# A change to a kernel

A Trainium2 kernel in raw Bass. Each change is traced through the code before it is run; then its result is given, and at the end why.

## The inputs

From the reference program:

~~~python
D_MODEL = 1024
BATCH = 1
SEQ = 1024
DEPTH = 1
HEAD = 64
RMS_EPS = 1e-6
A_WIDTH = D_MODEL
A_HEADS = A_WIDTH // HEAD
DECAY_LORA = 64
ICL_LORA = 64
GATE_LORA = 128
VRES_LORA = 32
A_COLS = 3 * A_WIDTH + DECAY_LORA + ICL_LORA + GATE_LORA
A_SPLITS = (A_WIDTH, 2 * A_WIDTH, 3 * A_WIDTH, 3 * A_WIDTH + DECAY_LORA, 3 * A_WIDTH + DECAY_LORA + ICL_LORA)
GN_EPS = 64e-5
DILATION_GROUPS = ((128, 1), (512, 4), (2048, 16))
B_HEADS_PER_GROUP = 4
B_HEADS = B_HEADS_PER_GROUP * len(DILATION_GROUPS)
B_WIDTH = B_HEADS * HEAD
B_OUT = B_HEADS_PER_GROUP * HEAD
B_COLS = 3 * B_WIDTH
DIL_BLOCK = 128
ROPE_THETA = 10000.0
C_WIDTH = D_MODEL
C_GROUPS = 8
C_CHUNK = 128
C_COLS = 2 * C_WIDTH
LN_EPS = 1e-5
N_BRANCHES = 3
GATE_COLS = N_BRANCHES * D_MODEL
IN_COLS = A_COLS + B_COLS + C_COLS + GATE_COLS
IN_SPLITS = (A_COLS, A_COLS + B_COLS, A_COLS + B_COLS + C_COLS)
N_GROUPS = 4
EXPERTS_PER_GROUP = 8
N_EXPERTS = N_GROUPS * EXPERTS_PER_GROUP
TOP_K = 2
~~~

The reference program's inputs, by name, type and shape:

~~~text
x: float32 [1, 1024, 1024]
norm_mix: float32 [1, 1024]
w_in: float32 [1, 1024, 10752]
mu_a: float32 [1, 3328]
w_decay0: float32 [1, 1024]
w_decay2: float32 [1, 64, 1024]
a0: float32 [1, 1024]
a2: float32 [1, 64, 1024]
g2: float32 [1, 128, 1024]
k_k: float32 [1, 1024]
k_a: float32 [1, 1024]
r_k: float32 [1, 16, 64]
lnx_w: float32 [1, 1024]
lnx_b: float32 [1, 1024]
vres_mu: float32 [0, 32]
vres_w1: float32 [0, 1024, 32]
vres_w2: float32 [0, 32, 1024]
vres_b: float32 [0, 1024]
sgu_ln_w: float32 [1, 1024]
sgu_ln_b: float32 [1, 1024]
sgu_ws: float32 [1, 8, 128, 128]
sgu_bs: float32 [1, 8, 128]
gate_b: float32 [1, 3, 1024]
w_pa: float32 [1, 1024, 1024]
w_pb: float32 [1, 256, 1024]
w_pc: float32 [1, 1024, 1024]
w_out: float32 [1, 1024, 1024]
norm_ffn: float32 [1, 1024]
router_grp: float32 [1, 1024, 4]
router_grp_b: float32 [1, 4]
router_exp: float32 [1, 1024, 32]
router_exp_b: float32 [1, 32]
moe_w1: float32 [1, 32, 1024, 512]
moe_w3: float32 [1, 32, 1024, 512]
moe_w2: float32 [1, 32, 512, 1024]
norm_final: float32 [1024]
~~~

## The kernel

This version passes the check below. Parts that the changes do not touch are left out, as marked.

~~~python
from contextlib import ExitStack
import concourse.bass as bass
from concourse import mybir
import numpy as np
F32 = mybir.dt.float32
I32 = mybir.dt.int32
U32 = mybir.dt.uint32
ALU = mybir.AluOpType
ACT = mybir.ActivationFunctionType
AX = mybir.AxisListType
ds = bass.ds
P = 128
T = 1024
D = 1024
KT = D // P
NT = T // P
HALF = 512
HEAD = 64
A_WIDTH = D
PAIRS = A_WIDTH // P
CH = 64
NCH = T // CH
QC = 4
NQ = NCH // QC
# ... lines 25 to 40 left out
N_EXPERTS = N_GROUPS * PER_GROUP
FF = D // 2
SLOTS = P
MAX_EXTRA = 2 * T // SLOTS - 1
# ... lines 45 to 51 left out
N_ROWS = _n
W0, A0, K_K, K_A, R_K, LNX_W, LNX_B, MU_R, MU_K, MU_V = range(10)
N_PAIR = 10
# ... lines 55 to 62 left out
LEVELS = 6
def constants():
    c = {}
    p = np.arange(P)
    row, col = np.meshgrid(p, p, indexing="ij")
    same = row // CH == col // CH
# ... lines 69 to 79 stand in the diff
    ang = (np.arange(T, dtype=np.float32)[None] * inv[:, None]).astype(np.float32)
    cos, sin = np.cos(ang), np.sin(ang)
    c["rope_cos"] = np.concatenate([cos] * 4)
# ... lines 83 to 99 left out
        self.sem, self.names, self.lead, self.seen = sem, names, lead, 0
    def start(self, engine):
        engine.sem_inc(self.sem, self.lead * len(self.names))
    def mark(self, name):
        assert self.names[self.seen % len(self.names)] == name, (name, self.names[self.seen % len(self.names)])
        self.seen += 1
        return self.sem
    def after(self, name, i=0):
        return (i + self.lead) * len(self.names) + self.names.index(name) + 1
class Kit:
    def __init__(self, nc, tag, ctx):
        self.nc, self.tag, self.ctx = nc, tag, ctx
    def sb(self, name, shape, dt=F32):
        return self.ctx.enter_context(self.nc.sbuf_tensor(f"{self.tag}_{name}", shape, dt))
    def ps(self, name, shape, dt=F32):
        return self.ctx.enter_context(self.nc.psum_tensor(f"{self.tag}_{name}", shape, dt))
    def sem(self, name):
        return self.ctx.enter_context(self.nc.semaphore(f"{self.tag}_{name}"))
    def steps(self, name, names, lead=1):
        return Steps(self.sem(name), names, lead)
def weight_columns(w, col, n):
    return w[:, ds(col, n)].rearrange("(k p) n -> p k n", p=P)
def phase_norm(nc, x, table_rows, ident_d, hT, table, ident):
    with ExitStack() as ctx:
# ... lines 124 to 127 left out
        rows = k.sb("rows", [N_ROWS, P])
# ... lines 129 to 137 left out
        V = k.steps("dve", ["mean", "rstd", "scaled", "hT"], 2)
# ... lines 139 to 162 left out
                    act.wait_ge(V.sem, V.after("mean", n))
# ... lines 164 to 176 left out
                    dve.wait_ge(A.sem, A.after("root", n))
# ... lines 178 to 181 left out
                    dve.wait_ge(M.sem, M.after("turned", n))
# ... lines 183 to 186 left out
        def _(pe):
# ... lines 188 to 191 left out
            with pe.Fori(0, NT // 2) as i:
                for u in range(2):
                    n = 2 * i + u
                    pe.wait_ge(V.sem, V.after("scaled", n))
                    for kt in range(KT):
                        mm = pe.transpose(pt[u][:, kt, :], xn[u][:, kt * P:(kt + 1) * P], ident[:, :])
                    mm.then_inc(M.mark("turned"), 1)
def phase_rwkv(nc, w_in, w_decay2, a2, g2, cd, hT, table, ident, ya_d, z_channel, z_token):
# ... lines 200 to 206 stand in the diff
        lo = k.sb("lo", [P, 2, T])
        lom = k.sb("lom", [P, 2])
        wt = k.sb("wt", [P, 3, KT, P])
        lw = k.sb("lw", [P, 3, P])
        prm = k.sb("prm", [P, N_PAIR])
        omp = k.sb("omp", [P, N_PAIR])
        r, kx, v, icl, cs, pw, pinv, kk, sq, rn = (
            k.sb(n, [P, T]) for n in ("r", "k", "v", "icl", "cs", "pw", "pinv", "kk", "sq", "rn"))
        sig = pinv
# ... lines 216 to 230 stand in the diff
        pp = k.ps("pp", [P, 8, HALF])
        y_stored = k.sem("y_stored")
        side_w_in = [k.sem(f"side_w_in{u}") for u in range(2)]
        side_mm = k.sem("side_mm")
        side_out = k.sem("side_out")
        side_stored = [k.sem(f"side_stored{u}") for u in range(2)]
        const_in = k.sem("const_in")
        lora_w_in = k.sem("lora_w_in")
        w_in_s = k.sem("w_in_s")
        cleared = k.sem("cleared")
# ... lines 241 to 257 stand in the diff
        def chunked(ap):
            return ap.rearrange("p (c t) -> p c t", t=CH)
        def bank2(b):
# ... lines 261 to 278 stand in the diff
                sp.dma_start(lw[0:64, 0, :], w_decay2[:, ds(p * P, P)]).then_inc(w_in_s, 16)
                sp.dma_start(lw[64:128, 1, :], a2[:, ds(p * P, P)]).then_inc(w_in_s, 16)
                sp.dma_start(lw[:, 2, :], g2[:, ds(p * P, P)]).then_inc(w_in_s, 16)
# ... lines 282 to 314 left out
            with sp.Fori(0, PAIRS - 1) as p:
                pair(p, False)
            pair(PAIRS - 1, True)
# ... lines 318 to 325 stand in the diff
            return mm
        def across(bank, lhsT, rhs):
            for h in range(2):
                mm = nc.tensor.matmul(pp[:, bank + h, :], lhsT, rhs[:, h * HALF:(h + 1) * HALF], start=True, stop=True)
            return mm
        @block.tensor
        def _(pe):
            PM.start(pe)
            CM.start(pe)
# ... lines 335 to 341 stand in the diff
                def side_token(j, h):
                    pe.wait_ge(side_w_in[1], 16 * p + 16)
                    pe.wait_ge(side_out, SIDE_UNITS * p + j + 1)
# ... lines 345 to 349 left out
                pe.wait_ge(w_in_s, 96 * p + 96)
                pe.wait_ge(PV.sem, PV.after("Yv", p - 1))
# ... lines 352 to 371 stand in the diff
                            if kt == 0:
                                pe.wait_ge(side_out, SIDE_UNITS * p + 2 * q + h + 2)
                            mm = pe.matmul(pp[:, 7, :], side_w[0][:, kt, :], hT[:, kt, h * HALF:(h + 1) * HALF],
# ... lines 375 to 453 stand in the diff
                side_token(SIDE_UNITS - 1, 1)
                pe.wait_ge(PA.sem, PA.after("yc2", p))
                across(2, one_bd[:, :], sq).then_inc(PM.mark("var"), 1)
        @block.scalar
        def _(act):
# ... lines 459 to 461 left out
            for j in range(2):
                act.wait_ge(lora_mm, j + 1)
                act.activation(lo[:, j, :], bank2(2 * j), ACT.Copy, scale=lom[:, j:j + 1]).then_inc(lora_act, 1)
# ... lines 465 to 470 stand in the diff
                    act.wait_ge(PM.sem, PM.after(name, p))
                    act.activation(dst[:, :], bank2(bank), ACT.Copy, scale=omp[:, col:col + 1]).then_inc(PA.mark(name + "0"), 1)
# ... lines 473 to 479 left out
                act.wait_ge(PM.sem, PM.after("a", p))
                act.activation(icl[:, :], bank2(2), ACT.Sigmoid, bias=prm[:, A0:A0 + 1]).then_inc(PA.mark("icl"), 1)
                shifted("k", kx, 4, MU_K)
# ... lines 483 to 523 stand in the diff
                act.wait_ge(PV.sem, PV.after("Yv", p))
                act.activation(rn[:, :], rn[:, :], ACT.Sqrt).then_inc(PA.mark("yroot"), 1)
        @block.gpsimd
# ... lines 527 to 537 stand in the diff
            CV.start(dve)
            dve.tensor_scalar(lom[:, :], table[:, mu + 24:mu + 26], -1.0, 1.0, ALU.mult, ALU.add).then_inc(lora_dve, 1)
            for j in range(2):
                dve.wait_ge(lora_act, j + 1)
# ... lines 542 to 549 stand in the diff
                columns = table[:, first:first + 8 * N_PAIR].rearrange("p (a b) -> p a b", b=8)
                dve.wait_ge(PV.sem, PV.after("Yg", p - 1))
                dve.tensor_copy(prm[:, :].unsqueeze(2), columns[:, :, ds(p, 1)]).then_inc(PV.mark("prm"), 1)
                mine("prm")
                dve.tensor_scalar(omp[:, :], prm[:, :], -1.0, 1.0, ALU.mult, ALU.add).then_inc(PV.mark("omp"), 1)
                def shift(name, dst, bank, col):
                    dve.wait_ge(PA.sem, PA.after(name + "0", p))
                    dve.scalar_tensor_tensor(out=dst[:, 1:T], in0=bank2(bank)[:, 0:T - 1], scalar=prm[:, col:col + 1],
                                             in1=dst[:, 1:T], op0=ALU.mult, op1=ALU.add).then_inc(PV.mark(name), 1)
                dve.wait_ge(PA.sem, PA.after("sig", p))
                dve.tensor_tensor_scan(cs[:, :], running[:, :], sig[:, :], 0.0, ALU.mult, ALU.add).then_inc(PV.mark("cs"), 1)
                shift("k", kx, 4, MU_K)
                mine("k")
                dve.tensor_scalar(kk[:, :], kx[:, :], prm[:, K_K:K_K + 1], None, ALU.mult).then_inc(PV.mark("kk"), 1)
                mine("kk")
                dve.tensor_tensor(sq[:, :], kk[:, :], kk[:, :], ALU.mult).then_inc(PV.mark("kk2"), 1)
                dve.wait_ge(PA.sem, PA.after("icl", p))
                dve.tensor_scalar(rn[:, :], icl[:, :], prm[:, K_A:K_A + 1], omp[:, K_A:K_A + 1],
# ... lines 568 to 585 stand in the diff
                dve.tensor_scalar(ST[:, :, 1, 0:1], chunked(kk[:, :])[:, :, 0:1], -1.0, None,
                                  ALU.mult).then_inc(PV.mark("at1"), 1)
# ... lines 588 to 637 stand in the diff
                dve.wait_ge(PM.sem, PM.after("var", p))
                dve.tensor_scalar(rn[:, :], bank2(2), 1.0 / HEAD, GN_EPS, ALU.mult, ALU.add).then_inc(PV.mark("Yv"), 1)
                dve.wait_ge(PA.sem, PA.after("yroot", p))
# ... lines 641 to 651 left out
def phase_qkv(nc, w_in, cd, hT, QK, VS, y_extra, ya_d, yA):
    with ExitStack() as ctx:
# ... lines 654 to 661 left out
        pp = k.ps("pp", [P, 8, HALF])
        w_s = [k.sem(f"w_s{u}") for u in range(2)]
        wv_s = k.sem("wv_s")
        const_in = k.sem("const_in")
# ... lines 666 to 668 left out
        V = k.steps("dve", ["sin", "cos", "rot"], 2)
# ... lines 670 to 677 left out
        def bank2(b):
            return pp[:, b:b + 2, :].rearrange("p a n -> p (a n)")
# ... lines 680 to 773 left out
def phase_attend(nc, cd, scratch, QK, VS, ident, yB):
    with ExitStack() as ctx:
# ... lines 776 to 788 left out
        pp = k.ps("pp", [P, 8, HALF])
        const_in = k.sem("const_in")
        cleared = k.sem("cleared")
        stored = [k.sem(f"stored{u}") for u in range(2)]
        back = k.sem("back")
        M = [k.steps(f"pe{u}", ["S", "PT", "PV"]) for u in range(2)]
        A = [k.steps(f"act{u}", ["q0", "q1", "e0", "e1", "e2", "e3", "PT"]) for u in range(2)]
        V = [k.steps(f"dve{u}", ["mask", "max", "m", "neg", "rden", "O"]) for u in range(2)]
        CV = k.sem("combine_dve")
        CA = k.sem("combine_act")
        CM = k.sem("combine_pe")
# ... lines 800 to 820 left out
        def keys(group, j, pr, windows, blk):
            kt = QK[:, 6 + group * 2 + pr:7 + group * 2 + pr, :]
# ... lines 823 to 828 left out
        def _(sp):
            sp.dma_start(mask_two[:, :], cd["mask_two"]).then_inc(const_in, 16)
            sp.dma_start(mask_pair[:, :], cd["mask_pair"]).then_inc(const_in, 16)
            def pair(items):
                for u, i, group, j, windows, blk in items:
                    rows = scratch[group:group + 1, :, :].rearrange("a t c -> a c t")
                    rows = moving_tokens(rows, group, j, blk)
# ... lines 836 to 879 left out
        def _(act):
# ... lines 881 to 883 left out
            def pair(items):
                for u, i, group, j, windows, blk in items:
                    act.wait_ge(M[u].sem, M[u].after("S", i - 1))
                    for hf in range(2):
                        rows = slice(hf * HEAD, (hf + 1) * HEAD)
# ... lines 889 to 914 left out
        def _(dve):
# ... lines 916 to 918 left out
            def pair(items):
                for u, i, group, j, windows, blk in items:
                    W = windows * P
                    mask = mask_pair if group == 2 else mask_two
                    mask = mask[:, 0:P] if group == 2 else mask[:, (2 - windows) * P:2 * P]
                    dve.wait_ge(M[u].sem, M[u].after("S", i))
# ... lines 925 to 927 left out
                    dve.wait_ge(V[u].sem, V[u].after("mask", i))
# ... lines 929 to 939 left out
                    dve.wait_ge(M[u].sem, M[u].after("PV", i))
# ... lines 941 to 982 left out
        st = k.sb("st", [P, NT, 2, 6])
        ag = k.sb("ag", [P, NT, 2])
        rs = k.sb("rs", [P, NT])
        pp = k.ps("pp", [P, 8, HALF])
        v_in = [k.sem(f"v_in{t}") for t in range(NT)]
        u_in = [k.sem(f"u_in{t}") for t in range(2)]
        const_in = k.sem("const_in")
# ... lines 990 to 994 left out
        root = k.sem("root")
        stats = k.sem("stats")
        M = k.steps("pe", ["mix"], 2)
        V = k.steps("dve", ["norm", "w", "b", "bias", "out"], 2)
        block = ctx.enter_context(nc.Block())
        def bank2(b):
            return pp[:, b:b + 2, :].rearrange("p a n -> p (a n)")
# ... lines 1002 to 1083 left out
        pp = k.ps("pp", [P, 8, HALF])
# ... lines 1085 to 1089 left out
        V = k.steps("dve", [n for x in UNITS for n in
                            ((["bias" + x[0]] if x[1] == "0" else []) + ["p" + x] if x[2] == "0" else ["p" + x, "s" + x])])
# ... lines 1092 to 1165 left out
        st = [k.sb(f"st{u}", [P, 4]) for u in range(2)]
        pp = k.ps("pp", [P, 8, HALF])
# ... lines 1168 to 1170 left out
        cleared = k.sem("cleared")
# ... lines 1172 to 1174 left out
        turned = k.sem("turned")
        logits = k.sem("logits")
        A = k.steps("act", ["squares", "root"], 2)
        V = k.steps("dve", ["x2", "mean", "rstd", "h2", "hb", "logits"], 2)
        block = ctx.enter_context(nc.Block())
        def bank2(b):
            return pp[:, b:b + 2, :].rearrange("p a n -> p (a n)")
# ... lines 1182 to 1243 left out
                act.wait_ge(V.sem, V.after("mean", t))
# ... lines 1245 to 1254 left out
                dve.tensor_scalar(st[u][:, 1:2], st[u][:, 0:1], 1.0 / D, RMS_EPS, ALU.mult, ALU.add).then_inc(V.mark("mean"), 1)
                dve.wait_ge(A.sem, A.after("root", t))
# ... lines 1257 to 1273 left out
        before = k.sb("before", [P, P])
# ... lines 1275 to 1303 left out
        const_in = k.sem("const_in")
# ... lines 1305 to 1310 left out
        turned = k.sem("turned")
        cleared = k.sem("cleared")
# ... lines 1313 to 1431 left out
            pp = k.ps("pp", [P, 8, HALF])
# ... lines 1433 to 1443 left out
            def bank2(b):
                return pp[:, b:b + 2, :].rearrange("p a n -> p (a n)")
# ... lines 1446 to 1476 left out
                    pool.wait_ge(M.sem, M.after("turn", n - NB))
# ... lines 1478 to 1537 left out
                    dve.wait_ge(M.sem, M.after("turn", n))
# ... lines 1539 to 1552 left out
        st = [k.sb(f"st{u}", [P, 4]) for u in range(2)]
# ... lines 1554 to 1558 left out
        V = k.steps("dve", ["add1", "add2", "mean", "rstd", "out"], 2)
# ... lines 1560 to 1590 left out
                act.wait_ge(V.sem, V.after("mean", t))
# ... lines 1592 to 1605 left out
                dve.tensor_scalar(st[u][:, 1:2], st[u][:, 0:1], 1.0 / D, RMS_EPS, ALU.mult, ALU.add).then_inc(V.mark("mean"), 1)
                dve.wait_ge(A.sem, A.after("root", t))
# ... lines 1608 to 1611 left out
def program(nc, d, c, out):
    with ExitStack() as ctx:
        k = Kit(nc, "main", ctx)
        ident = k.sb("ident", [P, P])
# ... lines 1616 to 1621 left out
        with ExitStack() as mixers:
# ... lines 1623 to 1629 left out
            with ExitStack() as attention:
                ka = Kit(nc, "att", attention)
                QK = ka.sb("QK", [P, 2 * B_WIDTH // P, T])
# ... lines 1633 to 1652 left out
        return nc.dram_tensor(name, a.shape, mybir.dt.from_np(a.dtype), kind="ExternalInput").ap()
# ... lines 1654 to 1664 left out
    for name, shape in (("attn", (3, T, OUT_W)), ("x2", (T, D)), ("h2", (T, D)),
                        ("ya", (D, T)), ("z_channel", (4 * D, T)), ("z_token", (T, C_WIDTH)), ("tok", (slots, 1)), ("y", (slots, D))):
# ... lines 1667 to 1671 left out
~~~

## The check

Each version is built for the chip and then run in the instruction-level simulator with its race detector on. The run must end, and the outputs must be finite and agree with the reference within bounds. A version can fail by a data race, a semaphore race, a deadlock, NaN or inf, wrong values, a read of memory that it has not written, or a refusal by the build. The simulator fills memory that was never written with NaN and refuses most reads of bytes that still belong to an earlier tile. The race detector takes semaphore waits and drains, with what follows from them, as order. Queue order serves between TensorE's matmuls and transposes, except in the row-tile case below; on another engine it does not order a compute instruction's write after an earlier compute instruction's read, whatever the distance. It also counts as data races, when nothing orders them, two engines on one PSUM bank and 32-partition quadrant, reads included; two matmuls from different row tiles of one tiling mode into one bank and quadrant; and two Pool instructions in which different Q7 cores both read or both write the same 16 partitions, the cores being counted from each operand's start partition. A wait on an engine's compute instruction covers its earlier compute instructions. Most reads of SBUF or PSUM bytes last written under another tensor's name are refused, padding included.

## Change 1, to the kernel above

~~~diff
--- before.py
+++ after.py
@@ -69,11 +69,12 @@
     c["ident"] = np.eye(P)
     c["ones"] = np.ones((P, P))
     c["ones_bd"] = same
-    strict = same & (row < col)
-    upto = same & (row <= col)
-    c["gram_mask"] = np.concatenate([upto, strict], 1)
+    c["strict_bd"] = same & (row < col)
+    c["upto"] = (row % CH <= col)[:, :CH]
     lm = level_masks()
     c["level_mask"] = lm.transpose(1, 0, 2).reshape(P, -1)
+    c["level_fold"] = (lm[:, :, :CH] + lm[:, :, CH:]).transpose(1, 0, 2).reshape(P, -1)
+    c["fold"] = (row % CH == col)[:, :CH]
     c["level1_up"] = lm[0].T
     c["running"] = np.tile((np.arange(T) % CH != 0)[None], (P, 1))
     inv = (np.float32(10000.0) ** (-np.arange(0, HEAD, 2, dtype=np.float32) / np.float32(HEAD))).astype(np.float32)
@@ -200,7 +201,10 @@
     with ExitStack() as ctx:
         k = Kit(nc, "rwkv", ctx)
         one_bd = k.sb("ones_bd", [P, P])
-        gmask = k.sb("gmask", [P, 2 * P])
+        strict = k.sb("strict", [P, P])
+        upto = k.sb("upto", [P, CH])
+        fold = k.sb("fold", [P, CH])
+        lfold = k.sb("lfold", [P, LEVELS, CH])
         lmask = k.sb("lmask", [P, LEVELS, P])
         l1up = k.sb("l1up", [P, P])
         running = k.sb("running", [P, T])
@@ -216,15 +220,19 @@
         bonus, gate, Y = v, cs, kk
         ST = k.sb("ST", [P, NCH, 7, CH])
         BD = k.sb("BD", [P, QC, 6, P])
-        G = k.sb("G", [P, QC, 4, P])
-        TM = k.sb("TM", [P, QC, 5, P])
-        Tt = k.sb("Tt", [P, QC, P])
+        G = k.sb("G", [P, QC, 2, P])
+        TMf = k.sb("TMf", [P, QC, 3, CH])
+        TM = k.sb("TM", [P, QC, 4, P])
+        Tt = k.sb("Tt", [P, QC, CH])
         Nt = k.sb("Nt", [P, QC, P])
+        Xf = k.sb("Xf", [P, QC, CH])
         X = k.sb("X", [P, QC, P])
         UT = k.sb("UT", [P, QC, 2, P])
+        U0 = k.sb("U0", [P, QC, CH])
         ET = X
         RH = k.sb("RH", [P, QC, CH])
         S = k.sb("S", [P, 2, P])
+        Sf = k.sb("Sf", [P, 2, CH])
         y_out = k.sb("y_out", [P, T])
         side_w = [k.sb(f"side_w{u}", [P, KT, P]) for u in range(2)]
         side_z = [k.sb(f"side_z{u}", [P, HALF]) for u in range(2)]
@@ -241,17 +249,21 @@
         lora_mm = k.sem("lora_mm")
         lora_act = k.sem("lora_act")
         lora_dve = k.sem("lora_dve")
-        PM = k.steps("pe_pair", ["w", "a", "k", "r", "kk", "v", "rk", "g", "mean", "var"])
-        PA = k.steps("act_pair", ["sig", "icl", "k0", "P", "Pinv", "r0", "root", "v0", "V", "gate", "yc2", "yroot"])
-        PV = k.steps("dve_pair", ["prm", "omp", "cs", "k", "kk", "kk2", "ka", "kf", "r", "rk2", "rn", "rp",
-                                  "kn", "at0", "at1", "b", "bt", "kt", "rt", "Bh", "Kh", "v", "bonus", "S0",
+        PM = k.steps("pe_pair", ["w", "a", "k", "kk", "r", "v", "rk", "g", "mean", "var"])
+        PA = k.steps("act_pair", ["sig", "icl", "k0", "P", "Pinv", "root", "r0", "v0", "V", "gate", "yc2", "yroot"])
+        PV = k.steps("dve_pair", ["prm", "omp", "cs", "k", "kk", "kk2", "ka", "kf", "rn", "rp", "kn", "kt", "Kh", "r", "rk2", "rt",
+                                  "at0", "at1", "b", "bt", "Bh", "v", "bonus", "Sf0", "S0",
                                   "Yc", "Yv", "Yp", "Yn", "Yl", "Yb", "Yg"])
-        CM = k.steps("pe_chunk", ["gram", "X0", "turn", "X1", "T1", "N1", "Z0", "X2", "T2", "N2", "X3", "T3", "N3",
-                                  "X4", "T4", "N4", "X5", "N5", "UT", "E", "RH", "S0", "S1", "S2", "S3", "Y"])
-        CA = k.steps("act_chunk", ["bd0", "bd1", "TM", "Z0", "UT0", "UT1", "RH", "Y"])
-        CV = k.steps("dve_chunk", ["G0", "G1", "G2", "G3", "X0", "T0", "N0m", "N0", "X1", "T1", "N1",
-                                   "X2", "T2", "N2", "X3", "T3", "N3", "X4", "T4", "N4", "X5", "N5",
-                                   "diag", "E", "S0", "S1", "S2", "S3"])
+        levels = range(1, LEVELS)
+        grow = range(1, LEVELS - 1)
+        CM = k.steps("pe_chunk", ["gram", "turn", "X0", "X1", "T1", "N1", "Z0"]
+                     + [n for lv in levels[1:] for n in ([f"X{lv}", f"T{lv}", f"N{lv}"] if lv in grow else [f"X{lv}", f"N{lv}"])]
+                     + ["UT", "ER", "S0", "S1", "S2", "S3", "Y"])
+        CA = k.steps("act_chunk", ["TMf", "TM0", "TM1", "Z0", "U00", "U01", "U0", "Y"])
+        CV = k.steps("dve_chunk", ["G0", "G1", "X0", "T0", "N0m", "N0", "Gf"]
+                     + [n for lv in levels for n in ([f"Xf{lv}", f"X{lv}", f"T{lv}", f"N{lv}"] if lv in grow else [f"X{lv}", f"N{lv}"])]
+                     + ["Ta", "diag", "E", "RH"] + [n for u in range(QC) for n in (f"Sf{u}", f"S{u}")])
+        bd_ready = k.sem("bd_ready")
         block = ctx.enter_context(nc.Block())
         mu = ROWS["mu_a"][0]
         first = ROWS["w_decay0"][0]
@@ -261,18 +273,30 @@
             return pp[:, b:b + 2, :].rearrange("p a n -> p (a n)")
         def bank4(b):
             return pp[:, b, :].rearrange("p (u n) -> p u n", u=QC)
+        def folded(b):
+            return pp[:, b, 0:QC * CH].rearrange("p (u n) -> p u n", u=QC)
+        er = pp[:, 1:3, 0:2 * (P + CH)].rearrange("p b (u n) -> p b u n", u=2)
+        def twice(ap):
+            return ap.unsqueeze(2).to_broadcast([P, ap.shape[1], 2, CH])
+        def heads(ap):
+            return ap.rearrange("p u (h n) -> p u h n", h=2)
+        def heads_mask(mask, n):
+            return mask.rearrange("p (h n) -> p h n", h=2).unsqueeze(1).to_broadcast([P, n, 2, CH])
         def over_chunks(ap):
             return ap.unsqueeze(1).to_broadcast([P, QC, P])
+        CLEARED = 4
         SIDE_UNITS = 2 * NQ + 2
         @block.sync
         def _(sp):
-            for dst, src in ((one_bd[:, :], cd["ones_bd"]), (gmask[:, :], cd["gram_mask"]),
+            for dst, src in ((one_bd[:, :], cd["ones_bd"]), (strict[:, :], cd["strict_bd"]),
+                             (upto[:, :], cd["upto"]), (fold[:, :], cd["fold"]),
+                             (lfold[:, :, :].rearrange("p l n -> p (l n)"), cd["level_fold"]),
                              (lmask[:, :, :].rearrange("p l n -> p (l n)"), cd["level_mask"]),
                              (l1up[:, :], cd["level1_up"]), (running[:, :], cd["running"])):
                 sp.dma_start(dst, src).then_inc(const_in, 16)
             for j in range(2):
                 sp.dma_start(wt[:, j, :, :], weight_columns(w_in, 3 * A_WIDTH + j * P, P)).then_inc(lora_w_in, 16)
-            sp.wait_ge(cleared, 3)
+            sp.wait_ge(cleared, CLEARED)
             sp.wait_ge(lora_mm, 2)
             def weights(p):
                 sp.wait_ge(PM.sem, PM.after("g", p - 1))
@@ -318,8 +342,8 @@
             for u in range(2):
                 sp.wait_ge(side_stored[u], 16 * (PAIRS * SIDE_UNITS // 2 + 1))
             sp.wait_ge(y_stored, 16 * (PAIRS + 1))
-        def project(bank, w):
-            for h in range(2):
+        def project(bank, w, halves=(0, 1)):
+            for h in halves:
                 for kt in range(KT):
                     mm = nc.tensor.matmul(pp[:, bank + h, :], w[:, kt, :], hT[:, kt, h * HALF:(h + 1) * HALF],
                                           start=kt == 0, stop=kt == KT - 1)
@@ -335,7 +359,7 @@
             pe.wait_ge(lora_w_in, 32)
             project(0, wt[:, 0, :, :]).then_inc(lora_mm, 1)
             project(2, wt[:, 1, :, :]).then_inc(lora_mm, 1)
-            pe.wait_ge(const_in, 5 * 16)
+            pe.wait_ge(const_in, 8 * 16)
             pe.wait_ge(lora_act, 4)
             pe.wait_ge(lora_dve, 3)
             with pe.Fori(0, PAIRS) as p:
@@ -352,20 +376,22 @@
                 across(0, lw[:, 0, :], lo[:, 0, :]).then_inc(PM.mark("w"), 1)
                 across(2, lw[:, 1, :], lo[:, 0, :]).then_inc(PM.mark("a"), 1)
                 project(4, wt[:, 1, :, :]).then_inc(PM.mark("k"), 1)
-                pe.wait_ge(PA.sem, PA.after("icl", p))
-                project(0, wt[:, 0, :, :]).then_inc(PM.mark("r"), 1)
+                pe.wait_ge(side_out, SIDE_UNITS * p + 1)
+                project(6, wt[:, 0, :, :], (0,))
                 pe.wait_ge(PV.sem, PV.after("kk2", p))
                 across(4, one_bd[:, :], sq).then_inc(PM.mark("kk"), 1)
-                project(2, wt[:, 2, :, :]).then_inc(PM.mark("v"), 1)
+                project(6, wt[:, 0, :, :], (1,)).then_inc(PM.mark("r"), 1)
+                pe.wait_ge(PA.sem, PA.after("icl", p))
+                project(0, wt[:, 2, :, :]).then_inc(PM.mark("v"), 1)
                 pe.wait_ge(PV.sem, PV.after("rk2", p))
-                across(0, one_bd[:, :], rn).then_inc(PM.mark("rk"), 1)
+                across(2, one_bd[:, :], rn).then_inc(PM.mark("rk"), 1)
                 side_token(0, 0)
-                pe.wait_ge(PV.sem, PV.after("v", p))
-                across(2, lw[:, 2, :], lo[:, 1, :]).then_inc(PM.mark("g"), 1)
+                pe.wait_ge(PV.sem, PV.after("rn", p))
+                across(4, lw[:, 2, :], lo[:, 1, :]).then_inc(PM.mark("g"), 1)
                 with pe.Fori(0, NQ) as q:
                     it = p * NQ + q
                     def side(first, last):
-                        for m in range(first, last):
+                        for m in range(first, min(last, 2 * KT)):
                             h, kt = m // KT, m % KT
                             if m == 0:
                                 pe.wait_ge(side_w_in[0], 16 * it + 16)
@@ -375,79 +401,76 @@
                                            start=kt == 0, stop=kt == KT - 1)
                             if kt == KT - 1:
                                 mm.then_inc(side_mm, 1)
-                    pe.wait_ge(CA.sem, CA.after("bd1", it))
+                    pe.wait_ge(bd_ready, 2 * it + 2)
+                    pe.wait_ge(PA.sem, PA.after("gate", p))
+                    pe.wait_ge(CA.sem, CA.after("Y", it - 1))
                     pe.wait_ge(CV.sem, CV.after("S3", it - 1))
                     for u in range(QC):
-                        for j, half in ((4, 0), (5, 256)):
-                            st = ST[:, ds(q * QC + u, 1), 0:2, :].rearrange("p c a t -> p (c a) t")
-                            mm = pe.matmul(pp[:, u, half:half + 256].rearrange("p (a h t) -> p a h t", a=2, h=2),
-                                           BD[:, u, j, :], st.unsqueeze(2).to_broadcast([P, 2, 2, CH]),
-                                           start=True, stop=True)
+                        st = ST[:, ds(q * QC + u, 1), 0:2, :].rearrange("p c a t -> p (c a t)")
+                        for b in range(2):
+                            mm = pe.matmul(pp[:, u // 2, (u % 2) * 256 + b * P:(u % 2) * 256 + (b + 1) * P],
+                                           BD[:, u, 4 + b, :], st, start=True, stop=True)
                     mm.then_inc(CM.mark("gram"), 1)
-                    side(0, 3)
-                    pe.wait_ge(CV.sem, CV.after("G3", it))
-                    for u in range(QC):
-                        mm = pe.matmul(bank4(4)[:, u, :], G[:, u, 1, :], ident[:, :], start=True, stop=True)
-                    mm.then_inc(CM.mark("X0"), 1)
                     for u in range(QC):
                         for j in range(4):
-                            mm = pe.transpose(pp[:, u, j * P:(j + 1) * P], BD[:, u, j, :], ident[:, :])
+                            mm = pe.matmul(pp[:, 2 + u // 2, (u % 2) * 256 + j * CH:(u % 2) * 256 + (j + 1) * CH],
+                                           BD[:, u, j, :], fold[:, :], start=True, stop=True)
                     mm.then_inc(CM.mark("turn"), 1)
-                    for lv in range(1, LEVELS):
-                        pe.wait_ge(CV.sem, CV.after(f"T{lv - 1}", it))
+                    pe.wait_ge(CV.sem, CV.after("G1", it))
+                    for u in range(QC):
+                        mm = pe.matmul(folded(4)[:, u, :], G[:, u, 0, :], fold[:, :], start=True, stop=True)
+                    mm.then_inc(CM.mark("X0"), 1)
+                    side(0, 2)
+                    for lv in levels:
+                        pe.wait_ge(CV.sem, CV.after("T0" if lv == 1 else f"T{lv - 1}", it))
                         for u in range(QC):
-                            mm = pe.matmul(bank4(4)[:, u, :], G[:, u, 1, :], Tt[:, u, :], start=True, stop=True)
+                            mm = pe.matmul(folded(4)[:, u, :], G[:, u, 0, :], Tt[:, u, :], start=True, stop=True)
                         mm.then_inc(CM.mark(f"X{lv}"), 1)
-                        side(2 * lv + 1, 2 * lv + 2)
+                        side(2 * lv, 2 * lv + 1)
+                        if lv in grow:
+                            pe.wait_ge(CV.sem, CV.after(f"Xf{lv}", it))
+                            for u in range(QC):
+                                mm = pe.matmul(folded(5)[:, u, :], Nt[:, u, :], Xf[:, u, :], start=True, stop=True)
+                            mm.then_inc(CM.mark(f"T{lv}"), 1)
                         pe.wait_ge(CV.sem, CV.after(f"X{lv}", it))
-                        if lv < LEVELS - 1:
-                            for u in range(QC):
-                                mm = pe.matmul(bank4(5)[:, u, :], Nt[:, u, :], X[:, u, :], start=True, stop=True)
-                            mm.then_inc(CM.mark(f"T{lv}"), 1)
                         for u in range(QC):
                             mm = pe.matmul(bank4(6)[:, u, :], X[:, u, :], Nt[:, u, :], start=True, stop=True)
                         mm.then_inc(CM.mark(f"N{lv}"), 1)
                         if lv == 1:
-                            pe.wait_ge(CA.sem, CA.after("TM", it))
+                            pe.wait_ge(CA.sem, CA.after("TMf", it))
                             for u in range(QC):
-                                mm = pe.matmul(bank4(0)[:, u, :], G[:, u, 3, :], TM[:, u, 4, :], start=True, stop=True)
+                                mm = pe.matmul(folded(1)[:, u, :], G[:, u, 1, :], TMf[:, u, 2, :], start=True, stop=True)
                             mm.then_inc(CM.mark("Z0"), 1)
-                        side(2 * lv + 2, 2 * lv + 3)
+                        side(2 * lv + 1, 2 * lv + 2)
                     pe.wait_ge(CV.sem, CV.after("N5", it))
                     pe.wait_ge(CA.sem, CA.after("Z0", it))
                     for u in range(QC):
-                        mm = pe.matmul(pp[:, u // 2, (u % 2) * 256:(u % 2) * 256 + 256], Nt[:, u, :],
-                                       TM[:, u, 0:2, :].rearrange("p a n -> p (a n)"), start=True, stop=True)
+                        mm = pe.matmul(bank4(0)[:, u, :], Nt[:, u, :], TMf[:, u, 0:2, :].rearrange("p a n -> p (a n)"),
+                                       start=True, stop=True)
                     mm.then_inc(CM.mark("UT"), 1)
-                    side(13, 16)
-                    pe.wait_ge(CA.sem, CA.after("UT1", it))
+                    side(12, 14)
+                    pe.wait_ge(CV.sem, CV.after("Ta", it))
                     for u in range(QC):
-                        mm = pe.matmul(bank4(2)[:, u, :], UT[:, u, 1, :], TM[:, u, 2, :], start=True, stop=True)
-                    mm.then_inc(CM.mark("E"), 1)
+                        mm = pe.matmul(er[:, u // 2, u % 2, :], UT[:, u, 1, :], TM[:, u, 2:4, :].rearrange("p a n -> p (a n)")[:, 0:P + CH],
+                                       start=True, stop=True)
+                    mm.then_inc(CM.mark("ER"), 1)
+                    side(14, 16)
+                    pe.wait_ge(CA.sem, CA.after("U0", it))
                     for u in range(QC):
-                        out = pp[:, 3, u * CH:(u + 1) * CH]
-                        pe.matmul(out, UT[:, u, 1, :], G[:, u, 0, 0:CH], start=True, stop=False)
-                        pe.matmul(out, UT[:, u, 1, :], G[:, u, 0, CH:P], start=False, stop=False)
-                        mm = pe.matmul(out, ident[:, :], ST[:, ds(q * QC + u, 1), 0, :].rearrange("p c t -> p (c t)"),
-                                       start=False, stop=True)
-                    mm.then_inc(CM.mark("RH"), 1)
-                    for u in range(QC):
-                        out = pp[:, 5 + u % 2, 0:P]
-                        pe.matmul(out, TM[:, u, 2, :], UT[:, u, 0, :], start=True, stop=False)
-                        pe.matmul(out, TM[:, u, 3, :], TM[:, u, 4, :], start=False, stop=False)
+                        out = pp[:, 5 + u % 2, 0:CH]
+                        pe.matmul(out, TM[:, u, 2, :], U0[:, u, :], start=True, stop=False)
+                        pe.matmul(out, TM[:, u, 0, :], TMf[:, u, 2, :], start=False, stop=False)
                         if u == 0:
-                            pe.wait_ge(CV.sem, CV.after("E", it))
+                            pe.wait_ge(CV.sem, CV.after("RH", it))
                         else:
+                            pe.wait_ge(CV.sem, CV.after(f"Sf{u - 1}", it))
+                        pe.matmul(out, ET[:, u, :], Sf[:, u % 2, :], start=False, stop=True).then_inc(CM.mark(f"S{u}"), 1)
+                        out = folded(3)[:, u, :]
+                        pe.matmul(out, UT[:, u, 0, :], TM[:, u, 3, 0:CH], start=True, stop=False)
+                        pe.matmul(out, TM[:, u, 1, :], TM[:, u, 3, CH:P], start=False, stop=False)
+                        if u > 0:
                             pe.wait_ge(CV.sem, CV.after(f"S{u - 1}", it))
-                        pe.matmul(out, ET[:, u, :], S[:, u % 2, :], start=False, stop=True).then_inc(CM.mark(f"S{u}"), 1)
-                        if u == 0:
-                            pe.wait_ge(CA.sem, CA.after("RH", it))
-                        out = pp[:, 3, (QC + u) * CH:(QC + u + 1) * CH]
-                        pe.matmul(out, S[:, u % 2, :], RH[:, u, :], start=True, stop=False)
-                        for lhsT, j in ((UT[:, u, 0, :], 0), (TM[:, u, 4, :], 2)):
-                            for h in range(2):
-                                mm = pe.matmul(out, lhsT, G[:, u, j, h * CH:(h + 1) * CH],
-                                               start=False, stop=j == 2 and h == 1)
+                        mm = pe.matmul(out, S[:, u % 2, :], RH[:, u, :], start=False, stop=True)
                     mm.then_inc(CM.mark("Y"), 1)
                 pe.wait_ge(CA.sem, CA.after("Y", p * NQ + NQ - 1))
                 across(0, one_bd[:, :], Y).then_inc(PM.mark("mean"), 1)
@@ -465,6 +488,7 @@
             act.wait_ge(lora_dve, 3)
             act.activation(lo[0:64, 0, :], lo[0:64, 0, :], ACT.Tanh).then_inc(lora_act, 1)
             act.activation(lo[:, 1, :], lo[:, 1, :], ACT.Sigmoid).then_inc(lora_act, 1)
+            act.wait_ge(cleared, CLEARED)
             with act.Fori(0, PAIRS) as p:
                 act.wait_ge(PV.sem, PV.after("omp", p))
                 def shifted(name, dst, bank, col):
@@ -483,41 +507,42 @@
                 act.wait_ge(PV.sem, PV.after("cs", p))
                 act.activation(pw[:, :], cs[:, :], ACT.Exp, scale=-DECAY_SCALE).then_inc(PA.mark("P"), 1)
                 act.activation(pinv[:, :], cs[:, :], ACT.Exp, scale=DECAY_SCALE).then_inc(PA.mark("Pinv"), 1)
-                shifted("r", r, 0, MU_R)
                 act.wait_ge(PV.sem, PV.after("rn", p))
                 act.activation(sq[:, :], sq[:, :], ACT.Sqrt).then_inc(PA.mark("root"), 1)
-                shifted("v", v, 2, MU_V)
+                shifted("r", r, 6, MU_R)
+                shifted("v", v, 0, MU_V)
                 act.wait_ge(PV.sem, PV.after("v", p))
-                act.activation(ST[:, :, 4, :], chunked(v[:, :]), ACT.Copy).then_inc(PA.mark("V"), 1)
+                act.activation(ST[:, :, 3, :], chunked(v[:, :]), ACT.Copy).then_inc(PA.mark("V"), 1)
+                act.wait_ge(PV.sem, PV.after("Bh", p))
+                act.wait_ge(PA.sem, PA.after("V", p))
+                act.wait_ge(CM.sem, CM.after("turn", p * NQ - 1))
+                for h in range(2):
+                    rows = slice(h * CH, (h + 1) * CH)
+                    act.activation(BD[rows, :, :, h * CH:(h + 1) * CH], ST[rows, 0:QC, 1:7, :], ACT.Copy).then_inc(bd_ready, 1)
                 side_evacuate(0, 0)
                 act.wait_ge(PM.sem, PM.after("g", p))
                 act.wait_ge(PA.sem, PA.after("Pinv", p))
-                act.activation(gate[:, :], bank2(2), ACT.Copy).then_inc(PA.mark("gate"), 1)
+                act.activation(gate[:, :], bank2(4), ACT.Copy).then_inc(PA.mark("gate"), 1)
                 with act.Fori(0, NQ) as q:
                     it = p * NQ + q
-                    act.wait_ge(PV.sem, PV.after("S0", p))
-                    act.wait_ge(PA.sem, PA.after("V", p))
-                    act.wait_ge(CM.sem, CM.after("turn", it - 1))
+                    turned = pp[:, 2:4, :].rearrange("p b (u a n) -> p (b u) a n", u=2, a=4)
+                    act.wait_ge(CM.sem, CM.after("turn", it))
+                    act.activation(TMf[:, :, 1:3, :], turned[:, :, 0:3:2, :], ACT.Copy).then_inc(CA.mark("TMf"), 1)
                     for h in range(2):
                         rows = slice(h * CH, (h + 1) * CH)
-                        act.activation(BD[rows, :, :, h * CH:(h + 1) * CH], ST[rows, ds(q * QC, QC), 1:7, :],
-                                       ACT.Copy).then_inc(CA.mark(f"bd{h}"), 1)
-                    act.wait_ge(CM.sem, CM.after("turn", it))
-                    act.activation(TM[:, :, 1:5, :].rearrange("p u a n -> p u (a n)"), pp[:, 0:4, :],
-                                   ACT.Copy).then_inc(CA.mark("TM"), 1)
+                        act.activation(TM[rows, :, 0:3, h * CH:(h + 1) * CH], turned[rows, :, 1:4, :], ACT.Copy).then_inc(CA.mark(f"TM{h}"), 1)
                     act.wait_ge(CM.sem, CM.after("Z0", it))
-                    act.activation(TM[:, :, 0, :], bank4(0), ACT.Copy).then_inc(CA.mark("Z0"), 1)
+                    act.activation(TMf[:, :, 0, :], folded(1), ACT.Copy).then_inc(CA.mark("Z0"), 1)
                     side_evacuate(1 + 2 * q, 1)
                     act.wait_ge(CM.sem, CM.after("UT", it))
-                    for b in range(2):
-                        act.activation(UT[:, 2 * b:2 * b + 2, :, :].rearrange("p u a n -> p (u a n)"), pp[:, b, :],
-                                       ACT.Copy).then_inc(CA.mark(f"UT{b}"), 1)
+                    act.wait_ge(CV.sem, CV.after("Ta", it))
+                    for h in range(2):
+                        rows = slice(h * CH, (h + 1) * CH)
+                        act.activation(UT[rows, :, 0, h * CH:(h + 1) * CH], bank4(0)[rows, :, 0:CH], ACT.Copy).then_inc(CA.mark(f"U0{h}"), 1)
+                    act.activation(U0[:, :, :], bank4(0)[:, :, 0:CH], ACT.Copy).then_inc(CA.mark("U0"), 1)
                     side_evacuate(2 + 2 * q, 0)
-                    act.wait_ge(CM.sem, CM.after("RH", it))
-                    act.activation(RH[:, :, :].rearrange("p u t -> p (u t)"), pp[:, 3, 0:QC * CH],
-                                   ACT.Copy).then_inc(CA.mark("RH"), 1)
                     act.wait_ge(CM.sem, CM.after("Y", it))
-                    act.activation(Y[:, ds(q * QC * CH, QC * CH)], pp[:, 3, QC * CH:2 * QC * CH], ACT.Copy).then_inc(CA.mark("Y"), 1)
+                    act.activation(Y[:, ds(q * QC * CH, QC * CH)], pp[:, 3, 0:QC * CH], ACT.Copy).then_inc(CA.mark("Y"), 1)
                 act.wait_ge(PV.sem, PV.after("Yc", p))
                 act.activation(sq[:, :], Y[:, :], ACT.Square).then_inc(PA.mark("yc2"), 1)
                 side_evacuate(SIDE_UNITS - 1, 1)
@@ -527,11 +552,21 @@
         def _(pool):
             pool.memset(lw[:, :, :], 0.0).then_inc(cleared, 1)
             pool.memset(BD[:, :, :, :], 0.0).then_inc(cleared, 1)
-            pool.memset(S[:, :, :], 0.0).then_inc(cleared, 1)
+            pool.memset(TM[:, :, :, :], 0.0).then_inc(cleared, 1)
+            pool.memset(UT[:, :, :, :], 0.0).then_inc(cleared, 1)
             pool.sem_inc(side_out, 1)
             pool.sem_inc(y_stored, 16)
             for u in range(2):
                 pool.sem_inc(side_stored[u], 16)
+            pool.wait_ge(cleared, CLEARED)
+            with pool.Fori(0, PAIRS) as p:
+                with pool.Fori(1, NQ) as q:
+                    pool.wait_ge(bd_ready, 2 * (p * NQ + q))
+                    pool.wait_ge(CM.sem, CM.after("turn", p * NQ + q - 1))
+                    for h in range(2):
+                        rows = slice(h * CH, (h + 1) * CH)
+                        pool.tensor_copy(BD[rows, :, :, h * CH:(h + 1) * CH],
+                                         ST[rows, ds(q * QC, QC), 1:7, :]).then_inc(bd_ready, 1)
         @block.vector
         def _(dve):
             PV.start(dve)
@@ -542,8 +577,8 @@
                 dve.scalar_tensor_tensor(out=lo[:, j, 1:T], in0=bank2(2 * j)[:, 0:T - 1],
                                          scalar=table[:, mu + 24 + j:mu + 25 + j], in1=lo[:, j, 1:T],
                                          op0=ALU.mult, op1=ALU.add).then_inc(lora_dve, 1)
-            dve.wait_ge(cleared, 3)
-            dve.wait_ge(const_in, 5 * 16)
+            dve.wait_ge(cleared, CLEARED)
+            dve.wait_ge(const_in, 8 * 16)
             with dve.Fori(0, PAIRS) as p:
                 def mine(name):
                     dve.wait_ge(PV.sem, PV.after(name, p))
@@ -568,18 +603,23 @@
                                   ALU.mult, ALU.add).then_inc(PV.mark("ka"), 1)
                 mine("ka")
                 dve.tensor_tensor(kx[:, :], kx[:, :], rn[:, :], ALU.mult).then_inc(PV.mark("kf"), 1)
-                shift("r", r, 0, MU_R)
-                mine("r")
-                dve.scalar_tensor_tensor(out=rn[:, :], in0=r[:, :], scalar=prm[:, R_K:R_K + 1], in1=kx[:, :],
-                                         op0=ALU.mult, op1=ALU.mult).then_inc(PV.mark("rk2"), 1)
                 dve.wait_ge(PM.sem, PM.after("kk", p))
                 dve.tensor_scalar(sq[:, :], bank2(4), 1e-24, None, ALU.max).then_inc(PV.mark("rn"), 1)
+                mine("kf")
                 dve.wait_ge(PA.sem, PA.after("root", p))
                 dve.reciprocal(sq[:, :], sq[:, :]).then_inc(PV.mark("rp"), 1)
                 mine("rp")
                 dve.tensor_tensor(kk[:, :], kk[:, :], sq[:, :], ALU.mult).then_inc(PV.mark("kn"), 1)
                 mine("kn")
-                dve.wait_ge(PA.sem, PA.after("Pinv", p))
+                last = chunked(pw[:, :])[:, :, CH - 1:CH].to_broadcast([P, NCH, CH])
+                dve.tensor_tensor(ST[:, :, 6, :], chunked(kx[:, :]), chunked(pinv[:, :]), ALU.mult).then_inc(PV.mark("kt"), 1)
+                mine("kt")
+                dve.tensor_tensor(ST[:, :, 2, :], ST[:, :, 6, :], last, ALU.mult).then_inc(PV.mark("Kh"), 1)
+                shift("r", r, 6, MU_R)
+                mine("r")
+                dve.scalar_tensor_tensor(out=rn[:, :], in0=r[:, :], scalar=prm[:, R_K:R_K + 1], in1=kx[:, :],
+                                         op0=ALU.mult, op1=ALU.mult).then_inc(PV.mark("rk2"), 1)
+                dve.tensor_tensor(ST[:, :, 0, :], chunked(r[:, :]), chunked(pw[:, :]), ALU.mult).then_inc(PV.mark("rt"), 1)
                 dve.scalar_tensor_tensor(out=ST[:, :, 1, 1:CH], in0=chunked(kk[:, :])[:, :, 1:CH], scalar=-1.0,
                                          in1=chunked(pw[:, :])[:, :, 0:CH - 1], op0=ALU.mult,
                                          op1=ALU.mult).then_inc(PV.mark("at0"), 1)
@@ -588,50 +628,65 @@
                 dve.tensor_tensor(icl[:, :], kk[:, :], icl[:, :], ALU.mult).then_inc(PV.mark("b"), 1)
                 mine("b")
                 dve.tensor_tensor(ST[:, :, 5, :], chunked(icl[:, :]), chunked(pinv[:, :]), ALU.mult).then_inc(PV.mark("bt"), 1)
-                dve.tensor_tensor(ST[:, :, 6, :], chunked(kx[:, :]), chunked(pinv[:, :]), ALU.mult).then_inc(PV.mark("kt"), 1)
-                dve.tensor_tensor(ST[:, :, 0, :], chunked(r[:, :]), chunked(pw[:, :]), ALU.mult).then_inc(PV.mark("rt"), 1)
-                mine("kt")
-                last = chunked(pw[:, :])[:, :, CH - 1:CH].to_broadcast([P, NCH, CH])
-                dve.tensor_tensor(ST[:, :, 2, :], ST[:, :, 5, :], last, ALU.mult).then_inc(PV.mark("Bh"), 1)
-                dve.tensor_tensor(ST[:, :, 3, :], ST[:, :, 6, :], last, ALU.mult).then_inc(PV.mark("Kh"), 1)
-                shift("v", v, 2, MU_V)
+                mine("bt")
+                dve.tensor_tensor(ST[:, :, 4, :], ST[:, :, 5, :], last, ALU.mult).then_inc(PV.mark("Bh"), 1)
+                shift("v", v, 0, MU_V)
                 dve.wait_ge(PM.sem, PM.after("rk", p))
                 dve.wait_ge(PA.sem, PA.after("V", p))
-                dve.tensor_tensor(bonus[:, :], bank2(0), v[:, :], ALU.mult).then_inc(PV.mark("bonus"), 1)
+                dve.tensor_tensor(bonus[:, :], bank2(2), v[:, :], ALU.mult).then_inc(PV.mark("bonus"), 1)
+                dve.memset(Sf[:, 0, :], 0.0).then_inc(PV.mark("Sf0"), 1)
                 dve.memset(S[:, 0, :], 0.0).then_inc(PV.mark("S0"), 1)
                 with dve.Fori(0, NQ) as q:
                     it = p * NQ + q
                     def own(name):
                         dve.wait_ge(CV.sem, CV.after(name, it))
+                    grams = pp[:, 0:2, :].rearrange("p b (m a t) -> p (b m) a t", a=2, t=CH)
                     dve.wait_ge(CM.sem, CM.after("gram", it))
-                    for u in range(QC):
-                        dve.tensor_tensor(G[:, u, :, :].rearrange("p (b a) n -> p b (a n)", b=2),
-                                          pp[:, u, :].rearrange("p (b n) -> p b n", b=2),
-                                          gmask[:, :].unsqueeze(1).to_broadcast([P, 2, 2 * P]), ALU.mult).then_inc(CV.mark(f"G{u}"), 1)
+                    for h in range(2):
+                        dve.tensor_tensor(heads(G[:, 2 * h:2 * h + 2, :, :].rearrange("p u b n -> p (u b) n")),
+                                          twice(grams[:, 4 * h:4 * h + 4, 1, :]), heads_mask(strict[:, :], 4),
+                                          ALU.mult).then_inc(CV.mark(f"G{h}"), 1)
                     dve.wait_ge(CM.sem, CM.after("X0", it))
-                    dve.tensor_tensor(Tt[:, :, :], bank4(4), over_chunks(lmask[:, 0, :]), ALU.mult).then_inc(CV.mark("X0"), 1)
+                    dve.tensor_tensor(Tt[:, :, :], folded(4), lfold[:, 0:1, :].to_broadcast([P, QC, CH]), ALU.mult).then_inc(CV.mark("X0"), 1)
                     own("X0")
-                    dve.tensor_tensor(Tt[:, :, :], Tt[:, :, :], over_chunks(ident[:, :]), ALU.add).then_inc(CV.mark("T0"), 1)
-                    dve.tensor_tensor(Nt[:, :, :], G[:, :, 1, :], over_chunks(l1up[:, :]), ALU.mult).then_inc(CV.mark("N0m"), 1)
+                    dve.tensor_tensor(Tt[:, :, :], Tt[:, :, :], fold[:, :].unsqueeze(1).to_broadcast([P, QC, CH]),
+                                      ALU.add).then_inc(CV.mark("T0"), 1)
+                    dve.tensor_tensor(Nt[:, :, :], G[:, :, 0, :], over_chunks(l1up[:, :]), ALU.mult).then_inc(CV.mark("N0m"), 1)
                     own("N0m")
                     dve.tensor_tensor(Nt[:, :, :], Nt[:, :, :], over_chunks(ident[:, :]), ALU.add).then_inc(CV.mark("N0"), 1)
-                    for lv in range(1, LEVELS):
+                    dve.tensor_tensor(TM[:, :, 3, :].rearrange("p u (b n) -> p u b n", b=2),
+                                      grams[:, :, 0, :].rearrange("p (u b) n -> p u b n", b=2),
+                                      upto[:, :].unsqueeze(1).unsqueeze(1).to_broadcast([P, QC, 2, CH]), ALU.mult).then_inc(CV.mark("Gf"), 1)
+                    for lv in levels:
                         own(f"N{lv - 1}")
                         dve.wait_ge(CM.sem, CM.after(f"X{lv}", it))
-                        dve.tensor_tensor(X[:, :, :], bank4(4), over_chunks(lmask[:, lv, :]), ALU.mult).then_inc(CV.mark(f"X{lv}"), 1)
-                        if lv < LEVELS - 1:
+                        if lv in grow:
+                            dve.tensor_tensor(Xf[:, :, :], folded(4), lfold[:, lv:lv + 1, :].to_broadcast([P, QC, CH]),
+                                              ALU.mult).then_inc(CV.mark(f"Xf{lv}"), 1)
+                        dve.tensor_tensor(heads(X[:, :, :]), twice(folded(4)), heads_mask(lmask[:, lv, :], QC),
+                                          ALU.mult).then_inc(CV.mark(f"X{lv}"), 1)
+                        if lv in grow:
                             dve.wait_ge(CM.sem, CM.after(f"T{lv}", it))
-                            dve.tensor_tensor(Tt[:, :, :], Tt[:, :, :], bank4(5), ALU.add).then_inc(CV.mark(f"T{lv}"), 1)
+                            dve.tensor_tensor(Tt[:, :, :], Tt[:, :, :], folded(5), ALU.add).then_inc(CV.mark(f"T{lv}"), 1)
                         dve.wait_ge(CM.sem, CM.after(f"N{lv}", it))
                         dve.tensor_tensor(Nt[:, :, :], Nt[:, :, :], bank4(6), ALU.add).then_inc(CV.mark(f"N{lv}"), 1)
+                    dve.wait_ge(CM.sem, CM.after("UT", it))
+                    dve.tensor_tensor(heads(UT[:, :, 1, :]), twice(bank4(0)[:, :, CH:P]), heads_mask(one_bd[:, :], QC),
+                                      ALU.mult).then_inc(CV.mark("Ta"), 1)
                     last = chunked(pw[:, :])[:, ds(q * QC, QC), CH - 1:CH].to_broadcast([P, QC, P])
                     dve.tensor_tensor(ET[:, :, :], over_chunks(ident[:, :]), last, ALU.mult).then_inc(CV.mark("diag"), 1)
                     own("diag")
-                    dve.wait_ge(CM.sem, CM.after("E", it))
-                    dve.tensor_tensor(ET[:, :, :], ET[:, :, :], bank4(2), ALU.add).then_inc(CV.mark("E"), 1)
+                    dve.wait_ge(CM.sem, CM.after("ER", it))
+                    grown = ET[:, :, :].rearrange("p (b u) n -> p b u n", b=2)
+                    dve.tensor_tensor(grown, grown, er[:, :, :, 0:P], ALU.add).then_inc(CV.mark("E"), 1)
+                    dve.tensor_tensor(RH[:, :, :].rearrange("p (b u) n -> p b u n", b=2), er[:, :, :, P:P + CH],
+                                      ST[:, ds(q * QC, QC), 0, :].rearrange("p (b u) n -> p b u n", b=2), ALU.add).then_inc(CV.mark("RH"), 1)
                     for u in range(QC):
+                        state = pp[:, 5 + u % 2:6 + u % 2, 0:CH]
                         dve.wait_ge(CM.sem, CM.after(f"S{u}", it))
-                        dve.tensor_copy(S[:, (u + 1) % 2, :], pp[:, 5 + u % 2, 0:P]).then_inc(CV.mark(f"S{u}"), 1)
+                        dve.tensor_copy(Sf[:, (u + 1) % 2:(u + 1) % 2 + 1, :], state).then_inc(CV.mark(f"Sf{u}"), 1)
+                        dve.tensor_tensor(heads(S[:, (u + 1) % 2:(u + 1) % 2 + 1, :]), twice(state), heads_mask(one_bd[:, :], 1),
+                                          ALU.mult).then_inc(CV.mark(f"S{u}"), 1)
                 dve.wait_ge(PM.sem, PM.after("mean", p))
                 dve.scalar_tensor_tensor(out=Y[:, :], in0=bank2(0), scalar=-1.0 / HEAD, in1=Y[:, :], op0=ALU.mult,
                                          op1=ALU.add).then_inc(PV.mark("Yc"), 1)
~~~

### Trace

1. Hunks in order, what each alters.
 - Constants: `gram_mask` gives way to `strict_bd`, `upto`, `level_fold`, `fold`.
 - SBUF: `G` shrinks to 2 slots; new `TMf`, `Xf`, `U0`, `Sf`; `TM` has 4 slots, `Tt` is folded.
 - Steps lists: PM, PA, PV, CM, CA, CV reordered; new semaphore `bd_ready`.
 - Helpers: `folded`, `er` (banks 1 and 2), `twice`, `heads`; `CLEARED = 4`; 8 constant loads.
 - PE pair: r to banks 6, 7; v to 0, 1; rk to 2, 3; g to 4, 5.
 - PE chunk: gram to banks 0, 1; turn to 2, 3; Z0 to 1; UT to 0; ER to 1, 2; S to 5, 6; Y to 3.
 - ACT: first BD fill once per pair, `TMf`, `TM`, `U0` evacuations. The old `act.wait_ge(PV.sem, PV.after("S0", p))` goes.
 - Pool: memsets of `TM`, `UT`; loop filling BD for q = 1..3.
 - DVE: new order of pair work, folded masks, `Sf` and `S` states.

2. Constants and counts. The loads number one_bd, strict, upto, fold, lfold, lmask, l1up, running: 8, and both waits ask 8 * 16. Pool makes four `cleared` increments (lw, BD, TM, UT); SP, ACT, Pool and DVE wait for 4. These agree.

3. Slot meaning. ST is now 0 rt, 1 at, 2 Kh, 3 V, 4 Bh, 5 bt, 6 kt, so BD 0..5 is at, Kh, V, Bh, bt, kt. Gram takes `BD[:, u, 4 + b, :]` (bt, kt) against ST 0:2 (rt, at). Turn takes j 0..3. `turned[:, :, 0:3:2, :]` is at and V into `TMf` 1 and 2; `turned[rows, :, 1:4, :]` is Kh, V, Bh into `TM` 0..2. The S matmuls use TM 2 (Bh) with U0 and TM 0 (Kh) with V. The meanings hold.

4. Can `bd_ready` be met by the wrong increments? ACT adds 2 for q = 0, Pool 2 for each of q = 1..3: 8 per pair, equal to 2 * NQ. At p = 0, q = 1, Pool waits 2 and turn of it = 0, then raises to 4; PE for it = 1 waits 4. At p = 1, ACT waits `CM.after("turn", p * NQ - 1)`, that is turn of it = 3, which PE reached after seeing 8. It then raises to 10, and PE waits 2 * 4 + 2 = 10. Each increment follows the wait before it, so this closes.

5. Do Pool's half-row copies clash with its memset across Q7 cores? The copy at start partition 64 counts its cores from 64, unlike the 128-row memset. `pool.wait_ge(cleared, CLEARED)` stands between. Later copies keep the same core-to-partition map for each half. Both operands start at the same partition. No clash.

6. Does Pool read ST complete? It waits `bd_ready`, which ACT raises after `PV.after("Bh", p)` and `PA.after("V", p)`. kt, Kh, rt, at, bt all precede Bh on DVE. Closed.

7. Pair banks before the chunk loop. r in bank 6 waits `side_out` at SIDE_UNITS * p + 1, hence all of the former pair's side evacuations; earlier bank 6 reads are covered by `Yv`. kk overwrites bank 4 after `kk2`, which follows shift k. v overwrites bank 0 after `icl`, which follows sig on ACT. rk overwrites banks 2, 3 after `rk2`, PE having already waited `icl`. g overwrites 4, 5 after `rn`, the kk read. `side_token(0, 0)` comes after `rk2`, which follows the r shift that read bank 7. All closed.

8. First chunk of a pair, p = 0, q = 0. PE waits `bd_ready` 2, `PA.after("gate", p)`, `CA.after("Y", it - 1)` and `CV.after("S3", it - 1)`. For it = 0 the last two are met by the lead; for p > 0 they name the former pair's last chunk. PE then writes gram into banks 0, 1. The readers there are v0 on ACT and shift v on DVE. ACT passes `PV.after("v", p)` before V, and `bd_ready` follows. Gram is ordered.

9. Then, with no wait between, PE writes turn: `pe.matmul(pp[:, 2 + u // 2, ...], BD[:, u, j, :], fold[:, :]...)`, banks 2 and 3. The last user of these banks in this pair is rk: `across(2, one_bd[:, :], rn)` fills them, and DVE reads them in `dve.tensor_tensor(bonus[:, :], bank2(2), v[:, :], ALU.mult)`. Does anything order turn after bonus?
 - `bd_ready` comes from ACT, which waited for Bh, V and an old turn. Bonus stands after Bh and after shift v on DVE, so neither Bh nor v covers it.
 - V does not cover it either: bonus itself waits `PA.after("V", p)`, so it starts only after V.
 - `gate` waits `PM.after("g", p)` and `Pinv`; g on PE waited `rn`, far before bonus.
 - `S3` and `Y` belong to it - 1, the former pair or the lead.
 - `PV.after("S0", p)`, which stood after bonus and reached PE through `bd1`, is removed, and no printed line waits on bonus, Sf0 or S0.
 The first PE wait on DVE beyond bonus is `CV.after("G1", it)`, after turn.

10. Could left-out lines close it? Between the PE's rk and turn, hidden lines are the body of `side_token`; its printed waits are on side weights and `side_out`. `side_evacuate` on ACT is also hidden. The units they serve use the side banks; nothing printed ties them to bonus. The verdict rests on the printed lines: turn and bonus are unordered, on one bank and all four quadrants, by PE write and DVE read. The Trainium skill's PSUM page states that such accesses are not arbitrated by hardware and must be guarded by semaphore per bank and quadrant.

11. Timing makes the values likely intact, since bonus starts right after V while ACT still has BD copies, a side evacuation and gate to do; but the detector counts order by waits, not luck. The pair recurs eight times, each with the same gap.

12. Remaining places. Gf reads banks 0, 1; Z0 overwrites bank 1 only after `CV.after("X1", it)`, later on DVE. Bank 0 after UT: DVE reads for Ta, and ACT waits `Ta` before its U0 reads. ER in banks 1, 2 waits `Ta`, and PE has seen `CA` Z0, which follows the TM reads of banks 2, 3. Its 384 fp32 columns fit one bank. S alternates banks 5 and 6: u = 2 follows PE's wait on `S0`, so DVE's read of bank 5 is done. `Sf` and `S` slot 0 are set before RH, which PE awaits.

13. Operands. Each DVE operation has one PSUM input and fp32 data; Pool touches only SBUF; `TM`'s off-diagonal blocks and `UT` are zeroed under their own names. `TM` slot 3 and `TMf` are fully written before use. DVE lost its Pinv wait, but `root` follows Pinv on ACT. No refusal or deadlock appears.

14. Weighing: the one fault found is turn's write to banks 2 and 3 against bonus's read, with the removed S0 wait unreplaced. It lacks an order on every schedule, from the first pair. The forecast is a data race.

Verdict before the run: it fails with a data race (chance of passing: 7 in 100).

### Result

The version failed with a data race.

~~~text
PsumBankConflict: PSUM bank conflict (core 0): PE WRITE(rwkv_pp) and the earlier DVE READ(rwkv_pp) both use PSUM bank 2, partitions 0-31, and nothing orders them: the earlier instruction is DVE instruction #59 and engine PE is only synchronized with DVE instructions through #58.
Prior Instruction I-1396 : DVE TensorTensor wait:S[rwkv_act_pair]>=R[DVE_tmp_1393] out=[dt.float32@rwkv_v_set:[[1024, 128], [1, 1024]]] in=[dt.float32@rwkv_pp_set+1024:[[4096, 128], [1, 1024]], dt.float32@rwkv_v_set:[[1024, 128], [1, 1024]]] op=AluOpType.mult  update:S[rwkv_dve_pair]++1
Current Instruction I-746 :  PE Matmult out=[dt.float32@rwkv_pp_set+1024:[[4096, 128], [1, 64]]] in=[dt.float32@rwkv_fold_set:[[64, 128], [1, 64]], dt.float32@rwkv_BD_set:[[3072, 128], [1, 128]]] start_tensor_calc=True stop_tensor_calc=True tile_size=(128, 128) tile_position=(0, 0) 
~~~

## Trying a fix

Step 9 found this fault. `rwkv_pp_set+1024` is bank 2; I-1396 is bonus, DVE #59, and I-746, reading `rwkv_BD` and `rwkv_fold`, is turn. PE's coverage through #58 stops one short. PE needs its own wait on bonus; once per pair before the chunk loop suffices.

~~~diff
--- before.py
+++ after.py
@@ -389,4 +389,5 @@
                 pe.wait_ge(PV.sem, PV.after("rn", p))
                 across(4, lw[:, 2, :], lo[:, 1, :]).then_inc(PM.mark("g"), 1)
+                pe.wait_ge(PV.sem, PV.after("bonus", p))
                 with pe.Fori(0, NQ) as q:
                     it = p * NQ + q
~~~

The wait orders every turn of the pair after DVE's read of banks 2 and 3. It cannot close a cycle: bonus needs `rk` from PE, issued earlier, and V from ACT, which needs nothing PE does after `g`. No step or count changes. Later writers of bank 2, ER and var, follow turn on PE. The remaining risk is a second fault in the chunk loop that this early stop hid, such as wrong values. Chance of passing: 85 in 100.

The patched version passed the check.

The run confirms that the race is gone and that no fault behind it fails the check; the patched version was not run on a chip. The patch cures the fault: PE now has an order after bonus that it lacked. It keeps the whole change. It orders a little more than the fault requires: the pair's first gram, in banks 0 and 1, also waits for bonus, though only turn needs to.

## Why change 1 failed

The deciding rule is the check's PSUM bank rule: a PE write and a DVE read of one bank and quadrant need an order. The Trainium skill's PSUM page says that the chip does not arbitrate such accesses: an overlap in time raises an error, and the read mostly returns wrong data. The missing order is therefore real there. Before the change, ACT's wait on `S0`, passed to PE through `bd1`, protected bonus's read, which was then of banks 0 and 1.

The trace in hindsight. The forecast was right, and step 9 decided it. Step 10 left open the hidden bodies of `side_token` and `side_evacuate`; the first result settles that they add no such order. Step 7 used ACT's read of bank 0 for `sig`, whose line is left out. Step 11's remark that the values are likely intact is a guess, not run. Step 13's "Each DVE operation has one PSUM input" should read at most one: many, such as `diag` and the memsets, have none. The doubts closed in steps 4 to 8, 12 and 13 are supported by the pass of the patched version, which adds only one wait.

To carry over. When a change moves PSUM banks and drops a wait, list every earlier access by another engine to each reused bank and quadrant, and check that the new writer's remaining waits reach the last such access on each engine rather than the instruction just before it.
